# A change to a kernel

A Trainium2 kernel in raw Bass for eight cores. Each change is traced through the code before it is run; then its result is given, and at the end why.

## The inputs

From the reference program:

~~~python
D_MODEL = 1024
BATCH = 1
SEQ = 1024
DEPTH = 1
CHUNK = 64
D_MIX = D_MODEL
D_CONV = D_MIX // 2
CONV_WIDTH = 3
N_HEADS = 8
HEAD_DIM = (D_MIX - D_CONV) // N_HEADS
D_ATTN = N_HEADS * HEAD_DIM
ROT_DIM = HEAD_DIM // 4
ROPE_THETA = 500000.0
IDX_HEADS = 4
IDX_DIM = 64
IDX_ROT_DIM = IDX_DIM // 4
INDEX_TOPK = 256
Q_BLOCK = 128
EPS = 1e-6
SPLIT_SIZES = (
    D_CONV, D_CONV, D_CONV, D_CONV,
    D_ATTN, D_ATTN, D_ATTN, D_ATTN,
    IDX_HEADS * IDX_DIM, IDX_DIM, IDX_HEADS,
)
PROJ_DIM = sum(SPLIT_SIZES)
kernel_name = "hybrid_shortconv_dsa_sandwich"
_drawn_inputs = setup_inputs
def setup_inputs(seed: int = 0) -> dict:
    key = jax.random.key(seed)
    ks = jax.random.split(key, 7)
    x = jax.random.normal(ks[0], (BATCH, SEQ, D_MODEL), jnp.float32)
    norm_pre_g = 1.0 + 0.05 * jax.random.normal(ks[1], (DEPTH, D_MODEL), jnp.float32)
    w_in = jax.random.normal(ks[2], (DEPTH, D_MODEL, PROJ_DIM), jnp.float32) * (D_MODEL ** -0.5)
    conv_w = jax.random.normal(ks[3], (DEPTH, CONV_WIDTH, D_CONV), jnp.float32) * (CONV_WIDTH ** -0.5)
    w_out = jax.random.normal(ks[4], (DEPTH, D_MIX, D_MODEL), jnp.float32) * (D_MIX ** -0.5)
    norm_post_g = 1.0 + 0.05 * jax.random.normal(ks[5], (DEPTH, D_MODEL), jnp.float32)
    return {"x": x, "norm_pre_g": norm_pre_g, "w_in": w_in, "conv_w": conv_w,
            "w_out": w_out, "norm_post_g": norm_post_g}
def setup_inputs(seed=0):
    import zlib
    import numpy as np
    out = dict(_drawn_inputs(seed))
    spreads = {}
    factors = {}
    for name, (base, spread) in spreads.items():
        noise = np.random.default_rng([zlib.crc32(name.encode()), seed]).standard_normal(out[name].shape)
        drawn = base * np.exp(spread * noise) if base else spread * noise
        out[name] = __import__('jax').numpy.asarray(drawn.astype(out[name].dtype))
    for name, factor in factors.items():
        out[name] = (out[name] * factor).astype(out[name].dtype)
    return out
~~~

## The kernel

This version passes the check below. Parts that the changes do not touch are left out, as marked.

~~~python
from contextlib import ExitStack
import numpy as np
import concourse.bass as bass
from concourse import mybir
F32 = mybir.dt.float32
F32R = mybir.dt.float32r
BF16 = mybir.dt.bfloat16
I32 = mybir.dt.int32
I16 = mybir.dt.int16
U16 = mybir.dt.uint16
ALU = mybir.AluOpType
ACT = mybir.ActivationFunctionType
CORES = 8
P = 128
SEQ, DM = 1024, 1024
TILES = SEQ // P
KB = DM // P
HALF = 512
CHUNK = 64
TOPK = 256
HEADS, HD = 8, 64
IH = 4
ROT = 16
RH = ROT // 2
DC = 512
CB = DC // P
TAPS = 3
HALO = TAPS - 1
OWN = P + HALO
IQC = IH * HD + IH
PAIRS = HEADS // 2
BIG = 3.0e38
ADMIT, REFUSE = 3.4028235e38, -3.3895314e38
EPS = 1e-6
SCALE = HD ** -0.5
IDX_SCALE = (HD ** -0.5) * (IH ** -0.5)
BITS = 16
RANK0 = 2.0 * TOPK
WARM_UP = 8
K_UNITS = (0, 1, 6, 7)
Q_BLOCK, H_BLOCK, C_BLOCK, ZA_BLOCK, ZC_BLOCK, B_BLOCK = range(6)
BLOCK_COL = {"q": 4 * DC, "h": 0, "c": 2 * DC, "zc": 3 * DC, "b": DC, "za": 7 * DC}
Q_UNITS = tuple(range(2, 6))
V_UNITS = tuple(range(8, 12))
OWN_UNITS = {0: Q_UNITS, **{b: tuple(range(8 + 4 * b, 12 + 4 * b)) for b in range(1, 6)}}
OUT_UNITS = tuple(range(32, 40))
CONV_UNITS = OWN_UNITS[H_BLOCK] + OWN_UNITS[C_BLOCK]
RING = 5
FIRST_TAIL = V_UNITS[-1] + 2
TAIL_PLACES = (6, 3, 4, 0, 1, 2, 5)
FIRST = 2 * P
def steps(text):
    names = [(word.rstrip(".0123456789"), word) for word in text.split()]
    return [(name, *(int(n) for n in word[len(name):].split(".") if n)) for name, word in names]
SP_STEPS = steps("""w13 w14 w15 w16 w17 w18 w19 w20 w21 w22 w23 w24 w25 w26 w27 w28 w29 w30 w31 w32 w33 w34 w35 w36 w37 xr w38 w39""")
PE_STEPS = steps("""W1.0 W1.1 W1.2 W1.3 W2.0 W2.1 W2.2 W2.3 S0 W3.0 S1 W3.1 S2 T0 W3.2 W3.3 S3 T1 O0 W4.0 S4 W4.1 O1 W4.2 T2 W4.3 S5
T3 W5.0 W5.1 T4 O2 W5.2 O3 W5.3 S6 T5 Y S7 O4 T6 F0 O5 F1 T7 F2 O6 F3 O7 F4 F5 F6 F7""")
ACT_STEPS = steps("""v5 v6 v7 h20 h21 h22 h23 h24 h25 h26 e0 e1 h27 t0 e2 ta h28 t1 o0 h29 e3 h30 o1
h31 t2 h32 tc e4 t3 h33 h34 e5 o2 t4 h35 o3 h36 h37 t5 y e6 o4 h38 t6 e7 o5 t7 h39 o6 o7""")
DVE_STEPS = steps("""v5 v6 v7 hx u m0 m1 m2 p0 ga r0 r1 r2 m3 p1 o0 r3 cv o1 m4 p2 gz m5 p3 r4 r5 o2 p4 o3 gb m6 yq p5 y
r6 m7 o4 p6 o5 r7 p7 o6 o7""")
POOL_UNITS = tuple(range(20, 40))
TASKS = {2: ["Q"], 6: ["H11"], 13: ["R4", "R5"], 14: ["R6", "R7"], 16: ["V0", "B"], 18: ["V1"], 20: ["V2"], 23: ["V3"],
         25: ["K0"], 26: ["K1"], 27: ["V4"], 28: ["K2"], 29: ["K3"]}
V_BANK = (0, 1, 2, 3, 4, 5, 6, 7)
IDX_BANKS = (0, 1, 2)
CONV_BANK = {H_BLOCK: 0, C_BLOCK: 4}
LOGITS = [(h, n) for h in range(IH) for n in range(2)]
def build(nc, t_in, out):
    ctx = ExitStack()
    base = [(nc.sbuf_base + 63) // 64 * 64]
    size = {F32: 4, F32R: 4, BF16: 2, I32: 4}
    def place(name, shape, dt, at=None):
        n = (size[dt] * int(np.prod(shape[1:])) + 31) // 32 * 32
        off = base[0] if at is None else at
        if at is None:
            base[0] += n
        assert off + n <= nc.sbuf_usable_end, (name, off, n, nc.sbuf_usable_end)
        return nc.alloc_sbuf_tensor_at(name, shape, dt, offset=off), off, off + n
    def sem(name):
        return ctx.enter_context(nc.semaphore(name))
    with ctx:
        xh, X, _ = place("xh", [P, KB, SEQ], F32R)
        xl, o_xl, x_end = place("xl", [P, KB, SEQ], F32R)
        xraw, _, _ = place("xraw", [P, KB, SEQ], F32, o_xl)
        KH, o_KH, _ = place("KH", [P, PAIRS, SEQ], F32R)
        KL, o_KL, _ = place("KL", [P, PAIRS, SEQ], F32R)
        rotG, _, _ = place("rotG", [P, SEQ], F32, o_KH + (PAIRS - 1) * 4 * SEQ)
        rotX, _, _ = place("rotX", [P, SEQ], F32, o_KH + (PAIRS - 2) * 4 * SEQ)
        Kf, _, _ = place("Kf", [P, PAIRS, SEQ], F32, o_KL)
        sq, _, e = place("sq", [P, 2, SEQ], F32, o_KL)
        diag, _, _ = place("diag", [P, TILES, P], F32, o_KL)
        sqsum, _, e = place("sqsum", [P, SEQ], F32, e)
        xrow, _, e = place("xrow", [P, DM], F32, e)
        VP, o_V, _ = place("VP", [P, TILES, HEADS, 2, HD], F32R)
        wlo, o_wlo, _ = place("wlo", [P, RING, 2 * HALF], F32R)
        wraw, _, _ = place("wraw", [P, RING, 2 * HALF], F32, o_wlo)
        whi, _, _ = place("whi", [P, RING, 2 * HALF], F32R)
        ident, _, _ = place("ident", [P, P], F32)
        ones, _, _ = place("ones", [P, P], F32)
        rbc, o_rbc, _ = place("rbc", [P, SEQ], F32)
        bias, _, _ = place("bias", [P, SEQ], BF16, o_rbc)
        xo, o_xo, _ = place("xo", [P, 2, KB, P], F32R)
        xoh, xol = xo[:, 0, :, :], xo[:, 1, :, :]
        xg, _, _ = place("xg", [P, KB, OWN], F32)
        rotC, o_rot, _ = place("rotC", [P, SEQ], F32)
        rotS, _, _ = place("rotS", [P, SEQ], F32)
        QTh, _, _ = place("QTh", [P, PAIRS, P], F32R)
        QTl, _, _ = place("QTl", [P, PAIRS, P], F32R)
        key, o_key, _ = place("key", [P, SEQ], F32)
        kd, o_kd, _ = place("kd", [P, SEQ], F32)
        halo_row, _, _ = place("halo_row", [P, DM], F32, o_key)
        sqj, _, _ = place("sqj", [P, DM], F32, o_kd)
        x_first, _, _ = place("x_first", [P, SEQ], F32, o_kd)
        kt, _, _ = place("kt", [P, SEQ], I32, o_kd)
        adm2, _, _ = place("adm2", [P, SEQ], F32, o_kd)
# ... lines 117 to 120 left out
        def small(name, n):
            return place(name, [P, n], F32)[0]
        gp = small("gp", KB)
        taps, _, _ = place("taps", [P, CB, TAPS], F32)
# ... lines 125 to 128 left out
        half_rstd, half_rstd2, halo_rstd2 = small("half_rstd", 1), small("half_rstd2", 1), small("halo_rstd2", 1)
# ... lines 130 to 133 left out
        nmax, rsum, rinv = small("nmax", HEADS), small("rsum", HEADS), small("rinv", HEADS)
        sso, stdo, rstdo = small("sso", 4), small("stdo", 1), small("rstdo", 1)
        r1, r2 = small("r1", HEADS * RH), small("r2", HEADS * RH)
        wi2, _, e = place("wi2", [P, KB, P], F32R, o_V)
        kiraw, _, e = place("kiraw", [P, KB, HD], F32, e)
        iqh, o_iqh, e = place("iqh", [P, KB, IQC], F32R, e)
        iql, o_iql, e = place("iql", [P, KB, IQC], F32R, e)
        sq_third, _, _ = place("sq_third", [P, SEQ], F32, o_iqh)
        squares = (sq[:, 0, :], sq[:, 1, :], sq_third[:])
        iqraw, _, _ = place("iqraw", [P, KB, IQC], F32, o_iql)
        kk, o_kk, e = place("kk", [P, SEQ], F32, e)
        assert e <= o_V + (TILES - 1) * 2 * 4 * DC
        ks, _, _ = place("ks", [P, SEQ], F32, o_KL + (PAIRS - 1) * 4 * SEQ)
        kc, _, _ = place("kc", [P, SEQ], F32, o_kd)
        kiH, _, e = place("kiH", [P, SEQ], F32R, o_V)
        rl, _, e = place("rl", [P, 2, HALF], F32, e)
        adm, _, e = place("adm", [P, SEQ], F32, e)
        qiH, _, e = place("qiH", [P, IH, P], F32R, e)
        qiL, _, e = place("qiL", [P, IH, P], F32R, e)
        iq, _, e = place("iq", [P, (IH + 1) * HD], F32, e)
        last_v = o_V + (TILES - 1) * 2 * 4 * DC
        assert e <= o_kk
        qs, _, _ = place("qs", [P, DC], F32, last_v)
        mE, o_mE, o_mC = place("mE", [P, SEQ], F32, o_V + (TILES - 2) * 2 * 4 * DC)
        junk, _, _ = place("junk", [P, SEQ], BF16, o_mE)
        mC, _, _ = place("mC", [P, SEQ], F32, o_mC)
        Pr, o_Pr, e = place("Pr", [P, 2, SEQ], F32, X)
        PT, o_PT, e = place("PT", [P, 2, TILES, 2, P], F32R, e)
        hT, _, e = place("hT", [P, CB, OWN], F32, e)
        u, _, e = place("u", [P, CB, OWN], F32, e)
        cv, _, e = place("cv", [P, CB, P], F32, e)
        cv1, _, e = place("cv1", [P, CB, P], F32, e)
        cv2, _, e = place("cv2", [P, CB, P], F32, e)
        tz, _, e = place("tz", [P, DC], F32, e)
        gz, _, e = place("gz", [P, DC], F32, e)
        ga, _, e = place("ga", [P, DC], F32, e)
        yc, _, e = place("yc", [P, CB, P], F32, e)
        yf, _, e = place("yf", [P, PAIRS, P], F32, e)
        other, _, e = place("other", [P, 2, P], F32, e)
        yTh, _, e = place("yTh", [P, KB, P], F32R, e)
        yTl, _, e = place("yTl", [P, KB, P], F32R, e)
        assert e <= x_end
        oS, _, e = place("oS", [P, DM], F32, o_Pr)
        sqo, _, e = place("sqo", [P, DM], F32, e)
        xr, _, _ = place("xr", [P, DM], F32, o_xo)
        gP, _, _ = place("gP", [P, DM], F32, o_xo + 4 * DM)
        banks = ctx.enter_context(nc.psum_tensor("banks", [P, 8, HALF], F32))
        pb = [banks[:, b, :] for b in range(8)]
        names = """gp_loaded tables_loaded xo_loaded halo_loaded own_loaded adm_loaded adm2_loaded taps_loaded xr_loaded gP_loaded
            ki_swapped stored consts_ready ident_ready x_hi x_lo wi_hi wi_lo iqw_hi iqw_lo
            w_hi w_lo xg_ready xo_hi xo_lo squares own_squares sq_step first_hi first_lo std_ready rstd_ready own_rstd
            sums_psum diag_ready rbc_psum rbc_ready ki_psum ki_tmp ki_sum ki_raw ki_rope ki_hi ki_lo iq_psum iq_ready iq_rope qiT_psum qi_hi qi_lo
            logit_psum relu_ready key_step cand_ready below_ready search_step kd_ready sel_step bias_ready
            k_half k_psum k_raw k_gathered k_rope k_hi k_lo own_unit own_psum q_ready q_rope qT_psum qT_hi qT_lo v_psum v_unit v_hi v_lo
            r2_built r2_psum r2_ready h_ready u_ready conv_step tz_ready gated y_conv ga_ready s_psum s_masked p_ready t_psum
            t_hi t_lo p_inv ga_scaled o_psum o_other o_step o_summed y_attn gzT_psum yc_hi yc_lo ya_hi ya_lo out_unit out_psum out_sq out_step out_std out_scaled out_ready""".split()
        S = {n: sem(n) for n in names}
        x_loaded = [sem(f"x_loaded{k}") for k in range(KB)]
        x_first_loaded = [sem(f"x_first_loaded{n}") for n in range(2)]
        ki_w_loaded = [sem(f"ki_w_loaded{a}") for a in range(2)]
        iq_w_loaded = [sem(f"iq_w_loaded{a}") for a in range(2)]
        unit_loaded = [sem(f"unit_loaded{a}") for a in range(len(TAIL_PLACES))]
        k_back = [sem(f"k_back{a}") for a in range(PAIRS)]
        def v_parts(t):
            split = VP[:, t, :, :, :].rearrange("p (g r) s d -> p g (r s) d", r=2)
            return split[:, :, 0:4:3, :], split[:, :, 1:3, :]
        def v_psum(t):
            return pb[V_BANK[t]].rearrange("p (g s d) -> p g s d", s=2, d=HD)
        block = ctx.enter_context(nc.Block())
        def released(n):
            if n in K_UNITS:
                half, second = divmod(K_UNITS.index(n), 2)
                return (S["k_psum"], 4 * half + 4) if second else (S["k_half"], half + 1)
            if n in V_UNITS:
                return (S["v_unit"], n - V_UNITS[0] + 1) if n < V_UNITS[-1] else (S["v_psum"], TILES)
            if n in OUT_UNITS:
                return S["out_unit"], n - OUT_UNITS[0] + 1
            b, j = next((b, us.index(n)) for b, us in OWN_UNITS.items() if n in us)
            return (S["own_unit"], 3 * b + j + 1) if j < 3 else (S["own_psum"], b + 1)
        def place_of(n):
            return n % RING if n < FIRST_TAIL else TAIL_PLACES[(n - FIRST_TAIL) % len(TAIL_PLACES)]
        def unit_raw(n):
            a = place_of(n)
            return wraw[:, a, :] if a < RING else more_raw[a - RING][:]
        def unit_lo(n):
            a = place_of(n)
            return wlo[:, a, :] if a < RING else more_lo[a - RING][:]
        def unit_hi(n):
            a = place_of(n)
            return whi[:, a, :] if a < RING else more_hi[a - RING][:]
        def unit_is_hi(n):
            return S["w_hi"], sum(1 for m in range(n + 1) if m not in CONV_UNITS)
        def unit_is_split(n):
            return S["w_lo"], sum(1 for m in range(n + 1) if m not in CONV_UNITS)
        def unit_arrived(n):
            return unit_loaded[place_of(n)], 16 * sum(1 for m in range(n + 1) if place_of(m) == place_of(n))
        @block.sync
        def _(sp):
            def load_unit(n):
                if place_of(n) >= RING and n < FIRST_TAIL + len(TAIL_PLACES):
                    sp.wait_ge(*((S["bias_ready"], 1) if place_of(n) == RING else (S["k_rope"], 3)))
                elif n >= RING:
                    sp.wait_ge(*released(max(m for m in range(n) if place_of(m) == place_of(n))))
                sp.dma_start(unit_raw(n), t_in["units"][n]).then_inc(unit_loaded[place_of(n)], 16)
            def load_x(k):
                sp.dma_start(xraw[:, k, :], t_in["xT"][k]).then_inc(x_loaded[k], 16)
            with nc.allow_non_contiguous_dma(reason="small tables"):
                sp.dma_start(x_first[:, 0:HALF], t_in["xT"][0][:, 0:HALF]).then_inc(x_first_loaded[0], 16)
                sp.dma_start(gp[:], t_in["gains"]).then_inc(S["gp_loaded"], 16)
                sp.dma_start(kiraw[:, 0:4, :], t_in["w_ki"][:, 0:4, :]).then_inc(ki_w_loaded[0], 16)
                sp.dma_start(x_first[:, HALF:SEQ], t_in["xT"][0][:, HALF:SEQ]).then_inc(x_first_loaded[1], 16)
                load_unit(0)
                for k in (1, 2, 3):
# ... lines 247 to 270 left out
                def gather_k(b):
                    sp.wait_ge(S["k_raw"], 2 * b + 2)
                    for r in range(2):
                        to, of = 2 * ROT * b + ROT * r, HD * r
                        sp.dma_start(rotG[to:to + ROT, :], Kf[of:of + ROT, b, :]).then_inc(S["k_gathered"], 16)
                        sp.dma_start(rotX[to:to + RH, :], Kf[of + RH:of + ROT, b, :]).then_inc(S["k_gathered"], 16)
                        sp.dma_start(rotX[to + RH:to + ROT, :], Kf[of:of + RH, b, :]).then_inc(S["k_gathered"], 16)
                def scatter_k(b):
                    sp.wait_ge(S["k_rope"], 3)
                    for r in range(2):
                        of, to = 2 * ROT * b + ROT * r, HD * r
                        sp.dma_start(Kf[to:to + ROT, b, :], rotG[of:of + ROT, :]).then_inc(k_back[b], 16)
# ... lines 283 to 305 left out
        def _(pool):
            g = nc.gpsimd
            g.memset(ident[:], 0.0).then_inc(S["ident_ready"], 1)
            g.memset(ones[:], 1.0)
            g.memset(ss[:], 1.0)
            g.memset(eps[:], EPS)
            g.memset(zero[:], 0.0).then_inc(S["consts_ready"], 1)
            pool.wait_ge(S["ident_ready"], 1)
            g.affine_select(out=ident[:], in_=ident[:], compare_op=ALU.not_equal, fill=1.0, base=0,
                            pattern=[[-1, P]], channel_multiplier=1).then_inc(S["ident_ready"], 1)
            def split_unit(n):
                pool.wait_ge(*unit_is_hi(n))
                g.tensor_tensor(unit_lo(n), unit_raw(n), unit_hi(n).bitcast(F32), ALU.subtract).then_inc(S["w_lo"], 1)
            pool.wait_ge(*unit_is_hi(0))
            g.tensor_tensor(wlo[:, 0, FIRST:], wraw[:, 0, FIRST:], whi[:, 0, FIRST:].bitcast(F32), ALU.subtract).then_inc(S["w_lo"], 1)
            split_unit(1)
            pool.wait_ge(S["xo_loaded"], 16)
            pool.wait_ge(S["gp_loaded"], 16)
            g.tensor_tensor(xg[:], xg[:], gp[:].unsqueeze(2).to_broadcast((P, KB, OWN)), ALU.mult).then_inc(S["xg_ready"], 1)
            pool.wait_ge(S["xo_hi"], 1)
            g.tensor_tensor(xol, xg[:, :, HALO:OWN], xoh.bitcast(F32), ALU.subtract).then_inc(S["xo_lo"], 1)
            def rotate_k():
                pool.wait_ge(S["tables_loaded"], 64)
                pool.wait_ge(S["k_gathered"], 16 * 6 * PAIRS)
                g.tensor_tensor(rotX[:], rotX[:], rotS[:], ALU.mult).then_inc(S["k_rope"], 1)
                g.tensor_tensor(rotG[:], rotG[:], rotC[:], ALU.mult).then_inc(S["k_rope"], 1)
                pool.wait_ge(S["k_rope"], 2)
                g.tensor_tensor(rotG[:], rotG[:], rotX[:], ALU.add).then_inc(S["k_rope"], 1)
            def rest_of_k(b):
                pool.wait_ge(S["k_hi"], b + 1)
                g.tensor_tensor(KL[:, b, :], Kf[:, b, :], KH[:, b, :].bitcast(F32), ALU.subtract).then_inc(S["k_lo"], 1)
            for n in range(2, 11):
                split_unit(n)
            split_unit(11)
            rotate_k()
            for b in range(PAIRS):
                rest_of_k(b)
            for n in POOL_UNITS:
                split_unit(n)
        @block.tensor
        def _(pe):
            mm = nc.tensor.matmul
            def three(acc, lh, ll, rh, rl_, first, last):
                mm(acc, lh, rh, start=first, stop=False)
                mm(acc, lh, rl_, start=False, stop=False)
                return mm(acc, ll, rh, start=False, stop=last)
            def k_job(cb, n, k, unit, kk_):
                wh = unit_hi(unit).rearrange("p (k c) -> p k c", k=4)[:, kk_, (cb % 2) * P:(cb % 2 + 1) * P]
                wl = unit_lo(unit).rearrange("p (k c) -> p k c", k=4)[:, kk_, (cb % 2) * P:(cb % 2 + 1) * P]
                cols = slice(n * HALF, (n + 1) * HALF)
                return three(pb[3 + 2 * (cb % 2) + n], wh, wl, xh[:, k, cols], xl[:, k, cols], k == 0, k == KB - 1)
# ... lines 357 to 397 left out
            def own_unit(b, j, bank):
                n = OWN_UNITS[b][j]
                pe.wait_ge(*unit_is_split(n))
                hi, lo = unit_hi(n), unit_lo(n)
                for kk_ in range(2):
                    k = 2 * j + kk_
                    cols = slice(kk_ * HALF, (kk_ + 1) * HALF)
                    i = three(pb[bank], xoh[:, k, :], xol[:, k, :], hi[:, cols], lo[:, cols], k == 0, k == KB - 1)
                i.then_inc(S["own_unit"] if j < 3 else S["own_psum"], 1)
            def conv_unit(b, j):
                n = OWN_UNITS[b][j]
                pe.wait_ge(*unit_arrived(n))
                for k in (2 * j, 2 * j + 1):
                    for cb in range(CB):
                        cols = slice((k % 2) * HALF + cb * P, (k % 2) * HALF + (cb + 1) * P)
                        i = mm(pb[CONV_BANK[b] + cb][:, 0:OWN], unit_raw(n)[:, cols], xg[:, k, :], start=(k == 0), stop=(k == KB - 1))
                i.then_inc(S["own_unit"] if j < 3 else S["own_psum"], 1)
# ... lines 415 to 480 left out
            for kind, *at in PE_STEPS:
                a = at[0] if at else None
                if kind == "W":
# ... lines 484 to 490 left out
                    if a == ZC_BLOCK and j == 0:
                        pe.wait_ge(S["gated"], 1)
                    if a == B_BLOCK and j == 0:
                        pe.wait_ge(S["gated"], 2)
                    if a in CONV_BANK:
                        conv_unit(a, j)
                    else:
                        own_unit(a, j, 7)
                if kind == "S":
                    b0 = 5 * (a % 2)
                    blk, r = a // 2, HD * (a % 2)
                    if a == 0:
                        pe.wait_ge(S["qT_lo"], 1)
                    if a < 2:
                        pe.wait_ge(S["u_ready"] if a else S["h_ready"], 1)
                    pe.wait_ge(S["k_lo"], a // 2 + 1)
                    if a >= 2:
                        pe.wait_ge(S["s_masked"], a - 1)
                    for n in range(2):
                        cols = slice(n * HALF, (n + 1) * HALF)
                        i = three(pb[b0 + n], QTh[r:r + HD, blk, :], QTl[r:r + HD, blk, :], KH[r:r + HD, blk, cols], KL[r:r + HD, blk, cols], True, True)
                    i.then_inc(S["s_psum"], 1)
                if kind == "T":
                    pe.wait_ge(S["p_ready"], a + 1)
                    if a == 0:
                        pe.wait_ge(S["h_ready"], 1)
                    for hf in range(2):
                        if a >= 1:
                            pe.wait_ge(S["t_lo"], a)
                        for jj in range(4):
                            j = 4 * hf + jj
                            i = nc.tensor.transpose(pb[2 + hf][:, jj * P:(jj + 1) * P], Pr[:, a % 2, j * P:(j + 1) * P], ident[:])
                        i.then_inc(S["t_psum"], 1)
                if kind == "O":
                    pe.wait_ge(S["t_lo"], a + 1)
                    if a % 2:
                        pe.wait_ge(S["o_summed"], a)
                    elif a:
                        pe.wait_ge(S["y_attn"], a // 2)
                    else:
                        pe.wait_ge(S["u_ready"], 1)
                        pe.wait_ge(S["v_lo"], TILES)
                    for j in range(TILES):
                        i = mm(pb[4][:, 0:2 * P], VP[:, j, a, :, :].rearrange("p s d -> p (s d)"),
                               PT[:, a % 2, j, :, :].rearrange("p s r -> p (s r)"), start=(j == 0), stop=(j == TILES - 1))
                    if a % 2:
                        pe.wait_ge(S["ga_scaled"], a + 1)
                        i = nc.tensor.transpose(pb[4][:, 2 * P:3 * P], ga[:, (a // 2) * P:(a // 2 + 1) * P], ident[:])
                    i.then_inc(S["o_psum"], 1)
                if kind == "Y":
                    pe.wait_ge(S["gated"], 3)
                    for b in range(CB):
                        i = nc.tensor.transpose(pb[7][:, b * P:(b + 1) * P], gz[:, b * P:(b + 1) * P], ident[:])
# ... lines 544 to 558 left out
        def _(act):
            A = nc.scalar.activation
            def round_unit(n):
                act.wait_ge(*unit_arrived(n))
                A(unit_hi(n), unit_raw(n), ACT.Copy).then_inc(S["w_hi"], 1)
            nc.scalar.preload_act_table(ACT.Sqrt)
            act.wait_ge(S["gp_loaded"], 16)
            def round_ki(a):
                act.wait_ge(ki_w_loaded[a], 16)
                A(wi2[:, 4 * a:4 * a + 4, 0:HD], kiraw[:, 4 * a:4 * a + 4, :], ACT.Copy).then_inc(S["wi_hi"], 1)
# ... lines 569 to 664 left out
            def count(step, src):
                act.wait_ge(S["cand_ready"], step + 1 + (step >= BITS))
                A(junk[:, HALF:SEQ], src, ACT.Sign, scale=-1.0, bias=cand[:], accum_out=below[:]).then_inc(S["below_ready"], 1)
# ... lines 668 to 682 left out
            for kind, *at in ACT_STEPS:
# ... lines 684 to 698 left out
                if kind == "t":
                    if a >= 2:
                        act.wait_ge(S["o_psum"], a - 1)
                    act.wait_ge(S["t_psum"], 2 * a + 2)
                    A(PT[:, a % 2, :, 0, :], banks[:, 2:4, :].rearrange("p b (j s) -> p (b j) s", s=P), ACT.Copy).then_inc(S["t_hi"], 1)
                if kind == "o":
                    r, o = HD * (a % 2), HD * (1 - a % 2)
                    act.wait_ge(S["o_psum"], a + 1)
                    if a >= 2:
                        act.wait_ge(S["o_summed"], a - 1)
                    A(other[r:r + HD, 0, :], pb[4][o:o + HD, 0:P], ACT.Copy).then_inc(S["o_other"], 1)
                if kind == "y":
                    act.wait_ge(S["y_conv"], 1)
                    A(yTh[:, 0:CB, :], yc[:], ACT.Copy).then_inc(S["yc_hi"], 1)
            nc.scalar.preload_act_table(ACT.Sqrt)
            act.wait_ge(S["t_lo"], HEADS)
            act.wait_ge(S["ya_lo"], PAIRS)
            for n in range(2):
                act.wait_ge(S["out_psum"], n + 1)
                A(sqo[:, n * HALF:(n + 1) * HALF], pb[n], ACT.Square, accum_out=sso[:, n:n + 1]).then_inc(S["out_sq"], 1)
            act.wait_ge(S["out_step"], 1)
            A(stdo[:], sso[:, 2:3], ACT.Sqrt, bias=eps[:], scale=1.0 / DM).then_inc(S["out_std"], 1)
            act.wait_ge(S["out_ready"], 2)
            nc.scalar.dma_start(out[:, HALF:DM], oS[:, HALF:DM]).then_inc(S["stored"], 16)
        @block.vector
        def _(dve):
            V = nc.vector
# ... lines 726 to 740 left out
            def rest_of_ki(a):
                dve.wait_ge(S["wi_hi"], a + 1)
                V.tensor_tensor(wi2[:, 4 * a:4 * a + 4, HD:P], kiraw[:, 4 * a:4 * a + 4, :], wi2[:, 4 * a:4 * a + 4, 0:HD].bitcast(F32), ALU.subtract).then_inc(S["wi_lo"], 1)
            def rest_of_x(k, raw, cols):
                return V.scalar_tensor_tensor(xl[:, k, cols], raw, gp[:, k:k + 1], xh[:, k, cols].bitcast(F32), ALU.mult, ALU.subtract)
# ... lines 746 to 791 left out
            def scale_k(j):
                b, n = divmod(j, 2)
                cols = slice(n * HALF, (n + 1) * HALF)
                dve.wait_ge(S["k_psum"], j + 1)
                if j == 0:
                    dve.wait_ge(S["rbc_psum"], 2)
                    dve.wait_ge(S["own_squares"], 2)
                V.tensor_tensor(Kf[:, b, cols], pb[3 + 2 * (b % 2) + n], rbc[:, cols], ALU.mult).then_inc(S["k_raw"], 1)
            def rest_of_v(t):
                hi, lo = v_parts(t)
                dve.wait_ge(S["v_hi"], t + 1)
                for s in range(2):
                    i = V.scalar_tensor_tensor(lo[:, :, s, :], v_psum(t)[:, :, s, :], rstd[:, t:t + 1], hi[:, :, s, :].bitcast(F32), ALU.mult, ALU.subtract)
                i.then_inc(S["v_lo"], 1)
# ... lines 806 to 825 left out
            V.tensor_scalar(r2_diag[:, HALO:OWN], ident[:], own, own, ALU.mult, ALU.mult).then_inc(S["r2_built"], 1)
            V.tensor_scalar(r2_diag[:, 0:HALO], ident[:, 0:HALO], halo_rstd2[:], None, ALU.mult).then_inc(S["r2_built"], 1)
# ... lines 828 to 830 left out
            KEY_STEP = S["key_step"]
# ... lines 832 to 847 left out
            def task(s):
                if s[0] == "R":
                    scale_k(int(s[1:]))
                if s[0] == "V":
                    rest_of_v(int(s[1:]))
                if s[0] == "Q":
                    dve.wait_ge(S["qT_hi"], 1)
                    V.tensor_tensor(QTl[:].rearrange("p b s -> p (b s)"), pb[7], QTh[:].bitcast(F32).rearrange("p b s -> p (b s)"), ALU.subtract).then_inc(S["qT_lo"], 1)
            SM = S["search_step"]
# ... lines 857 to 893 left out
            dve.wait_ge(S["below_ready"], 2 * BITS + 1)
            V.tensor_scalar(need[:], mC[:, SEQ - 1:SEQ], below[:], 0.5, ALU.add, ALU.mult).then_inc(st, 1)
            dve.wait_ge(st, at + 3)
            V.scalar_tensor_tensor(mE[:], mC[:], need[:], mE[:], ALU.is_le, ALU.mult).then_inc(st, 1)
            dve.wait_ge(st, at + 4)
            V.scalar_tensor_tensor(mE[:], key[:], cand[:], mE[:], ALU.is_le, ALU.subtract).then_inc(st, 1)
            dve.wait_ge(st, at + 5)
            dve.wait_ge(S["adm2_loaded"], 16)
            V.scalar_tensor_tensor(bias[:], mE[:], -BIG, adm2[:], ALU.mult, ALU.min).then_inc(S["bias_ready"], 1)
            CS = S["conv_step"]
            for kind, *at in DVE_STEPS:
                a = at[0] if at else None
                if kind == "v":
                    rest_of_v(a)
                if kind == "hx":
                    dve.wait_ge(S["own_psum"], H_BLOCK + 1)
                    dve.wait_ge(S["r2_ready"], 1)
                    V.tensor_tensor(hT[:], banks[:, 0:CB, 0:OWN], r2b[:].unsqueeze(1).to_broadcast((P, CB, OWN)), ALU.mult).then_inc(S["h_ready"], 1)
                if kind == "u":
                    dve.wait_ge(S["own_psum"], C_BLOCK + 1)
                    dve.wait_ge(S["h_ready"], 1)
                    V.tensor_tensor(u[:], banks[:, CB:2 * CB, 0:OWN], hT[:], ALU.mult).then_inc(S["u_ready"], 1)
                if kind == "cv":
                    dve.wait_ge(S["taps_loaded"], 16)
                    dve.wait_ge(S["u_ready"], 1)
                    for tap, to in ((2, cv), (1, cv1), (0, cv2)):
                        V.tensor_tensor(to[:], u[:, :, tap:tap + P], taps[:, :, tap:tap + 1].to_broadcast((P, CB, P)), ALU.mult).then_inc(CS, 1)
                    dve.wait_ge(CS, 2)
                    V.tensor_tensor(cv[:], cv[:], cv1[:], ALU.add).then_inc(CS, 1)
                    dve.wait_ge(CS, 4)
                    V.tensor_tensor(cv[:], cv[:], cv2[:], ALU.add).then_inc(CS, 1)
                if kind == "ga":
                    dve.wait_ge(S["tz_ready"], 1)
                    V.scalar_tensor_tensor(ga[:], tz[:], 1.0, pb[7], ALU.add, ALU.mult).then_inc(S["gated"], 1)
                    dve.wait_ge(S["gated"], 1)
                    V.tensor_scalar(ga[:], ga[:], half_rstd[:], None, ALU.mult).then_inc(S["ga_ready"], 1)
                if kind == "gz":
                    dve.wait_ge(S["tz_ready"], 2)
                    V.scalar_tensor_tensor(gz[:], tz[:], 1.0, pb[7], ALU.add, ALU.mult).then_inc(S["gated"], 1)
                if kind == "gb":
                    dve.wait_ge(S["own_psum"], B_BLOCK + 1)
                    dve.wait_ge(S["gated"], 2)
                    V.scalar_tensor_tensor(gz[:], pb[7], half_rstd2[:], gz[:], ALU.mult, ALU.mult).then_inc(S["gated"], 1)
                if kind == "m":
                    b0 = 5 * (a % 2)
                    dve.wait_ge(S["s_psum"], a + 1)
                    if a == 0:
                        dve.wait_ge(S["bias_ready"], 1)
                    if a >= 2:
                        dve.wait_ge(S["t_psum"], 2 * (a - 1))
                    V.tensor_tensor_reduce(Pr[:, a % 2, :], banks[:, b0:b0 + 2, :].rearrange("p b s -> p (b s)"), bias[:],
                                           -SCALE, BIG, ALU.add, ALU.min, nmax[:, a:a + 1]).then_inc(S["s_masked"], 1)
                if kind == "r":
                    mine = slice(a * HD, (a + 1) * HD)
                    dve.wait_ge(S["p_ready"], a + 1)
                    V.reciprocal(rinv[:, a:a + 1], rsum[:, a:a + 1]).then_inc(S["p_inv"], 1)
                    dve.wait_ge(S["ga_ready"], 1)
                    dve.wait_ge(S["p_inv"], a + 1)
                    V.tensor_scalar(ga[:, mine], ga[:, mine], rinv[:, a:a + 1], None, ALU.mult).then_inc(S["ga_scaled"], 1)
                if kind == "p":
                    dve.wait_ge(S["t_hi"], a + 1)
                    V.tensor_tensor(PT[:, a % 2, :, 1, :], banks[:, 2:4, :].rearrange("p b (j s) -> p (b j) s", s=P),
                                    PT[:, a % 2, :, 0, :].bitcast(F32), ALU.subtract).then_inc(S["t_lo"], 1)
                if kind == "o":
                    rows = slice(HD * (a % 2), HD * (a % 2) + HD)
                    pair = a // 2
                    dve.wait_ge(S["o_other"], a + 1)
                    V.tensor_tensor(other[rows, 1, :], pb[4][rows, 0:P], other[rows, 0, :], ALU.add).then_inc(S["o_step"], 1)
                    dve.wait_ge(S["o_step"], a + 1)
                    V.tensor_tensor(yf[rows, pair, :], pb[4][rows, P:2 * P], other[rows, 1, :], ALU.add).then_inc(S["o_summed"], 1)
                    if a % 2:
                        dve.wait_ge(S["o_summed"], a + 1)
                        V.tensor_tensor(yf[:, pair, :], yf[:, pair, :], pb[4][:, 2 * P:3 * P], ALU.mult).then_inc(S["y_attn"], 1)
                        dve.wait_ge(S["y_attn"], pair + 1)
                        V.tensor_copy(yTh[:, 4 + pair, :], yf[:, pair, :]).then_inc(S["ya_hi"], 1)
                        dve.wait_ge(S["ya_hi"], pair + 1)
                        V.tensor_tensor(yTl[:, 4 + pair, :], yf[:, pair, :], yTh[:, 4 + pair, :].bitcast(F32), ALU.subtract).then_inc(S["ya_lo"], 1)
                if kind == "yq":
                    dve.wait_ge(S["gzT_psum"], 1)
                    dve.wait_ge(CS, 5)
                    V.tensor_tensor(yc[:].rearrange("p b s -> p (b s)"), pb[7], cv[:].rearrange("p b s -> p (b s)"), ALU.mult).then_inc(S["y_conv"], 1)
                if kind == "y":
                    dve.wait_ge(S["yc_hi"], 1)
                    V.tensor_tensor(yTl[:, 0:CB, :], yc[:], yTh[:, 0:CB, :].bitcast(F32), ALU.subtract).then_inc(S["yc_lo"], 1)
            dve.wait_ge(S["gP_loaded"], 16)
            dve.wait_ge(S["xr_loaded"], 16)
            for n in range(2):
                cols = slice(n * HALF, (n + 1) * HALF)
                dve.wait_ge(S["out_sq"], n + 1)
                if n == 1:
                    V.tensor_tensor(sso[:, 2:3], sso[:, 0:1], sso[:, 1:2], ALU.add).then_inc(S["out_step"], 1)
                V.tensor_tensor(oS[:, cols], pb[n], gP[:, cols], ALU.mult).then_inc(S["out_scaled"], 1)
            dve.wait_ge(S["out_std"], 1)
# ... lines 987 to 992 left out
def kernel(x, norm_pre_g, w_in, conv_w, w_out, norm_post_g):
# ... lines 994 to 1009 left out
    units = keys[0] + blocks[0] + keys[1] + [u for b in blocks[1:] for u in b]
# ... lines 1011 to 1032 left out
    aps = {n: nc.dram_tensor(n, a.shape, mybir.dt.from_np(a.dtype), kind="ExternalInput").ap() for n, a in maps[0].items()}
    out = nc.dram_tensor("out", (P, DM), F32, kind="ExternalOutput").ap()
# ... lines 1035 to 1038 left out
~~~

## The check

Each version is built for the chip and then run in the instruction-level simulator with its race detector on. The run must end, and the outputs must be finite and agree with the reference within bounds. A version can fail by a data race, a semaphore race, a deadlock, NaN or inf, wrong values, a read of memory that it has not written, or a refusal by the build. The simulator fills memory that was never written with NaN and refuses most reads of bytes that still belong to an earlier tile.

## Change 1, to the kernel above

~~~diff
--- before.py
+++ after.py
@@ -46,22 +46,25 @@
 OUT_UNITS = tuple(range(32, 40))
 CONV_UNITS = OWN_UNITS[H_BLOCK] + OWN_UNITS[C_BLOCK]
 RING = 5
-FIRST_TAIL = V_UNITS[-1] + 2
-TAIL_PLACES = (6, 3, 4, 0, 1, 2, 5)
+FIRST_TAIL = CONV_UNITS[-1] + 1
+CONV_PLACES = (2, 3, 4, 0)
+TAIL_PLACES = (6, 1, 5, 2, 3, 4, 0)
 FIRST = 2 * P
 def steps(text):
     names = [(word.rstrip(".0123456789"), word) for word in text.split()]
     return [(name, *(int(n) for n in word[len(name):].split(".") if n)) for name, word in names]
-SP_STEPS = steps("""w13 w14 w15 w16 w17 w18 w19 w20 w21 w22 w23 w24 w25 w26 w27 w28 w29 w30 w31 w32 w33 w34 w35 w36 w37 xr w38 w39""")
-PE_STEPS = steps("""W1.0 W1.1 W1.2 W1.3 W2.0 W2.1 W2.2 W2.3 S0 W3.0 S1 W3.1 S2 T0 W3.2 W3.3 S3 T1 O0 W4.0 S4 W4.1 O1 W4.2 T2 W4.3 S5
-T3 W5.0 W5.1 T4 O2 W5.2 O3 W5.3 S6 T5 Y S7 O4 T6 F0 O5 F1 T7 F2 O6 F3 O7 F4 F5 F6 F7""")
-ACT_STEPS = steps("""v5 v6 v7 h20 h21 h22 h23 h24 h25 h26 e0 e1 h27 t0 e2 ta h28 t1 o0 h29 e3 h30 o1
-h31 t2 h32 tc e4 t3 h33 h34 e5 o2 t4 h35 o3 h36 h37 t5 y e6 o4 h38 t6 e7 o5 t7 h39 o6 o7""")
-DVE_STEPS = steps("""v5 v6 v7 hx u m0 m1 m2 p0 ga r0 r1 r2 m3 p1 o0 r3 cv o1 m4 p2 gz m5 p3 r4 r5 o2 p4 o3 gb m6 yq p5 y
-r6 m7 o4 p6 o5 r7 p7 o6 o7""")
+SP_STEPS = steps("""w13 w20 w14 w15 w16 w17 w18 w19 w21 w22 w23 w24 w25 w26 w27 w28 w29 w30 w31 w32 w33 w34 w35 w36 w37 xr w38 w39""")
+PE_STEPS = steps("""W1.0 W1.1 W1.2 W1.3 W2.0 W2.1 W2.2 W2.3 S0 W3.0 W3.1 T0 W3.2 S1 T1 W3.3 O0 W4.0 T2 W4.1 O1 S2 T3 W4.2 O2 W4.3 T4 O3
+W5.0 S3 T5 W5.1 O4 W5.2 T6 O5 W5.3 T7 Y O6 F0 O7 F1 F2 F3 F4 F5 F6 F7""")
+ACT_STEPS = steps("""v5 v6 v7 h21 h22 h23 h24 e0 e1 h25 t0 h26 e2 h27 t1 ta g0 o0 h28 e3 t2 g1 h29 o1 e4 t3 g2 h30 e5
+o2 tc t4 g3 h31 o3 e6 h32 t5 g4 e7 o4 h33 t6 g5 o5 h34 t7 g6 h35 o6 g7 h36 o7 h37 h38 h39""")
+DVE_STEPS = steps("""v5 v6 v7 hx u m0 m1 p0 r0 r1 m2 p1 ga o0 m3 p2 r2 r3 o1 m4 p3 m5 o2 gz p4 r4 r5 o3 m6 p5 m7 o4 p6 r6 r7 o5
+gb p7 yq o6 o7""")
 POOL_UNITS = tuple(range(20, 40))
+CONV_AFTER = 27
 TASKS = {2: ["Q"], 6: ["H11"], 13: ["R4", "R5"], 14: ["R6", "R7"], 16: ["V0", "B"], 18: ["V1"], 20: ["V2"], 23: ["V3"],
-         25: ["K0"], 26: ["K1"], 27: ["V4"], 28: ["K2"], 29: ["K3"]}
+         25: ["K0"], 26: ["K1"], 27: ["V4"], 28: ["K2"], 29: ["K3"],
+         30: ["H20"]}
 V_BANK = (0, 1, 2, 3, 4, 5, 6, 7)
 IDX_BANKS = (0, 1, 2)
 CONV_BANK = {H_BLOCK: 0, C_BLOCK: 4}
@@ -95,7 +98,8 @@
         VP, o_V, _ = place("VP", [P, TILES, HEADS, 2, HD], F32R)
         wlo, o_wlo, _ = place("wlo", [P, RING, 2 * HALF], F32R)
         wraw, _, _ = place("wraw", [P, RING, 2 * HALF], F32, o_wlo)
-        whi, _, _ = place("whi", [P, RING, 2 * HALF], F32R)
+        whi, o_whi, _ = place("whi", [P, RING, 2 * HALF], F32R)
+        whi_raw, _, _ = place("whi_raw", [P, RING, 2 * HALF], F32, o_whi)
         ident, _, _ = place("ident", [P, P], F32)
         ones, _, _ = place("ones", [P, P], F32)
         rbc, o_rbc, _ = place("rbc", [P, SEQ], F32)
@@ -167,7 +171,6 @@
         tz, _, e = place("tz", [P, DC], F32, e)
         gz, _, e = place("gz", [P, DC], F32, e)
         ga, _, e = place("ga", [P, DC], F32, e)
-        yc, _, e = place("yc", [P, CB, P], F32, e)
         yf, _, e = place("yf", [P, PAIRS, P], F32, e)
         other, _, e = place("other", [P, 2, P], F32, e)
         yTh, _, e = place("yTh", [P, KB, P], F32R, e)
@@ -185,7 +188,7 @@
             sums_psum diag_ready rbc_psum rbc_ready ki_psum ki_tmp ki_sum ki_raw ki_rope ki_hi ki_lo iq_psum iq_ready iq_rope qiT_psum qi_hi qi_lo
             logit_psum relu_ready key_step cand_ready below_ready search_step kd_ready sel_step bias_ready
             k_half k_psum k_raw k_gathered k_rope k_hi k_lo own_unit own_psum q_ready q_rope qT_psum qT_hi qT_lo v_psum v_unit v_hi v_lo
-            r2_built r2_psum r2_ready h_ready u_ready conv_step tz_ready gated y_conv ga_ready s_psum s_masked p_ready t_psum
+            r2_built r2_psum r2_ready h_ready u_ready conv_step tz_ready gated y_conv s_psum s_masked p_ready t_psum
             t_hi t_lo p_inv ga_scaled o_psum o_other o_step o_summed y_attn gzT_psum yc_hi yc_lo ya_hi ya_lo out_unit out_psum out_sq out_step out_std out_scaled out_ready""".split()
         S = {n: sem(n) for n in names}
         x_loaded = [sem(f"x_loaded{k}") for k in range(KB)]
@@ -193,6 +196,7 @@
         ki_w_loaded = [sem(f"ki_w_loaded{a}") for a in range(2)]
         iq_w_loaded = [sem(f"iq_w_loaded{a}") for a in range(2)]
         unit_loaded = [sem(f"unit_loaded{a}") for a in range(len(TAIL_PLACES))]
+        second_loaded = [sem(f"second_loaded{a}") for a in range(RING)]
         k_back = [sem(f"k_back{a}") for a in range(PAIRS)]
         def v_parts(t):
             split = VP[:, t, :, :, :].rearrange("p (g r) s d -> p g (r s) d", r=2)
@@ -211,9 +215,15 @@
             b, j = next((b, us.index(n)) for b, us in OWN_UNITS.items() if n in us)
             return (S["own_unit"], 3 * b + j + 1) if j < 3 else (S["own_psum"], b + 1)
         def place_of(n):
+            if n in CONV_UNITS:
+                return CONV_PLACES[CONV_UNITS.index(n) // 2]
             return n % RING if n < FIRST_TAIL else TAIL_PLACES[(n - FIRST_TAIL) % len(TAIL_PLACES)]
+        def in_hi_half(n):
+            return n in CONV_UNITS and CONV_UNITS.index(n) % 2 == 1
         def unit_raw(n):
             a = place_of(n)
+            if in_hi_half(n):
+                return whi_raw[:, a, :]
             return wraw[:, a, :] if a < RING else more_raw[a - RING][:]
         def unit_lo(n):
             a = place_of(n)
@@ -226,15 +236,18 @@
         def unit_is_split(n):
             return S["w_lo"], sum(1 for m in range(n + 1) if m not in CONV_UNITS)
         def unit_arrived(n):
-            return unit_loaded[place_of(n)], 16 * sum(1 for m in range(n + 1) if place_of(m) == place_of(n))
+            if in_hi_half(n):
+                return second_loaded[place_of(n)], 16
+            return unit_loaded[place_of(n)], 16 * sum(1 for m in range(n + 1) if place_of(m) == place_of(n) and not in_hi_half(m))
         @block.sync
         def _(sp):
             def load_unit(n):
                 if place_of(n) >= RING and n < FIRST_TAIL + len(TAIL_PLACES):
                     sp.wait_ge(*((S["bias_ready"], 1) if place_of(n) == RING else (S["k_rope"], 3)))
                 elif n >= RING:
-                    sp.wait_ge(*released(max(m for m in range(n) if place_of(m) == place_of(n))))
-                sp.dma_start(unit_raw(n), t_in["units"][n]).then_inc(unit_loaded[place_of(n)], 16)
+                    before = CONV_UNITS[0] if n in CONV_UNITS else n
+                    sp.wait_ge(*released(max(m for m in range(before) if place_of(m) == place_of(n))))
+                sp.dma_start(unit_raw(n), t_in["units"][n]).then_inc(unit_arrived(n)[0], 16)
             def load_x(k):
                 sp.dma_start(xraw[:, k, :], t_in["xT"][k]).then_inc(x_loaded[k], 16)
             with nc.allow_non_contiguous_dma(reason="small tables"):
@@ -340,8 +353,20 @@
             rotate_k()
             for b in range(PAIRS):
                 rest_of_k(b)
+            def convolve():
+                done = S["conv_step"]
+                pool.wait_ge(S["taps_loaded"], 16)
+                pool.wait_ge(S["u_ready"], 1)
+                for tap, to in ((2, cv), (1, cv1), (0, cv2)):
+                    g.tensor_tensor(to[:], u[:, :, tap:tap + P], taps[:, :, tap:tap + 1].to_broadcast((P, CB, P)), ALU.mult).then_inc(done, 1)
+                pool.wait_ge(done, 2)
+                g.tensor_tensor(cv[:], cv[:], cv1[:], ALU.add).then_inc(done, 1)
+                pool.wait_ge(done, 4)
+                g.tensor_tensor(cv[:], cv[:], cv2[:], ALU.add).then_inc(done, 1)
             for n in POOL_UNITS:
                 split_unit(n)
+                if n == CONV_AFTER:
+                    convolve()
         @block.tensor
         def _(pe):
             mm = nc.tensor.matmul
@@ -497,19 +522,19 @@
                     else:
                         own_unit(a, j, 7)
                 if kind == "S":
-                    b0 = 5 * (a % 2)
-                    blk, r = a // 2, HD * (a % 2)
                     if a == 0:
                         pe.wait_ge(S["qT_lo"], 1)
-                    if a < 2:
-                        pe.wait_ge(S["u_ready"] if a else S["h_ready"], 1)
-                    pe.wait_ge(S["k_lo"], a // 2 + 1)
-                    if a >= 2:
-                        pe.wait_ge(S["s_masked"], a - 1)
+                        pe.wait_ge(S["u_ready"], 1)
+                    pe.wait_ge(S["k_lo"], a + 1)
+                    if a >= 1:
+                        pe.wait_ge(S["s_masked"], 2 * a)
                     for n in range(2):
                         cols = slice(n * HALF, (n + 1) * HALF)
-                        i = three(pb[b0 + n], QTh[r:r + HD, blk, :], QTl[r:r + HD, blk, :], KH[r:r + HD, blk, cols], KL[r:r + HD, blk, cols], True, True)
-                    i.then_inc(S["s_psum"], 1)
+                        for q, k, first, last in ((QTh, KH, True, False), (QTh, KL, False, False), (QTl, KH, False, True)):
+                            for half in range(2):
+                                r = HD * half
+                                i = mm(pb[5 * half + n], q[r:r + HD, a, :], k[r:r + HD, a, cols], start=first, stop=last)
+                    i.then_inc(S["s_psum"], 2)
                 if kind == "T":
                     pe.wait_ge(S["p_ready"], a + 1)
                     if a == 0:
@@ -523,10 +548,8 @@
                         i.then_inc(S["t_psum"], 1)
                 if kind == "O":
                     pe.wait_ge(S["t_lo"], a + 1)
-                    if a % 2:
+                    if a:
                         pe.wait_ge(S["o_summed"], a)
-                    elif a:
-                        pe.wait_ge(S["y_attn"], a // 2)
                     else:
                         pe.wait_ge(S["u_ready"], 1)
                         pe.wait_ge(S["v_lo"], TILES)
@@ -535,6 +558,8 @@
                                PT[:, a % 2, j, :, :].rearrange("p s r -> p (s r)"), start=(j == 0), stop=(j == TILES - 1))
                     if a % 2:
                         pe.wait_ge(S["ga_scaled"], a + 1)
+                        if a > 1:
+                            pe.wait_ge(S["y_attn"], a // 2)
                         i = nc.tensor.transpose(pb[4][:, 2 * P:3 * P], ga[:, (a // 2) * P:(a // 2 + 1) * P], ident[:])
                     i.then_inc(S["o_psum"], 1)
                 if kind == "Y":
@@ -707,9 +732,11 @@
                     if a >= 2:
                         act.wait_ge(S["o_summed"], a - 1)
                     A(other[r:r + HD, 0, :], pb[4][o:o + HD, 0:P], ACT.Copy).then_inc(S["o_other"], 1)
-                if kind == "y":
-                    act.wait_ge(S["y_conv"], 1)
-                    A(yTh[:, 0:CB, :], yc[:], ACT.Copy).then_inc(S["yc_hi"], 1)
+                if kind == "g":
+                    mine = slice(a * HD, (a + 1) * HD)
+                    act.wait_ge(S["gated"], 1)
+                    act.wait_ge(S["p_inv"], 2 * a + 2)
+                    A(ga[:, mine], ga[:, mine], ACT.Copy, scale=rinv[:, a:a + 1]).then_inc(S["ga_scaled"], 1)
             nc.scalar.preload_act_table(ACT.Sqrt)
             act.wait_ge(S["t_lo"], HEADS)
             act.wait_ge(S["ya_lo"], PAIRS)
@@ -900,7 +927,6 @@
             dve.wait_ge(st, at + 5)
             dve.wait_ge(S["adm2_loaded"], 16)
             V.scalar_tensor_tensor(bias[:], mE[:], -BIG, adm2[:], ALU.mult, ALU.min).then_inc(S["bias_ready"], 1)
-            CS = S["conv_step"]
             for kind, *at in DVE_STEPS:
                 a = at[0] if at else None
                 if kind == "v":
@@ -913,20 +939,9 @@
                     dve.wait_ge(S["own_psum"], C_BLOCK + 1)
                     dve.wait_ge(S["h_ready"], 1)
                     V.tensor_tensor(u[:], banks[:, CB:2 * CB, 0:OWN], hT[:], ALU.mult).then_inc(S["u_ready"], 1)
-                if kind == "cv":
-                    dve.wait_ge(S["taps_loaded"], 16)
-                    dve.wait_ge(S["u_ready"], 1)
-                    for tap, to in ((2, cv), (1, cv1), (0, cv2)):
-                        V.tensor_tensor(to[:], u[:, :, tap:tap + P], taps[:, :, tap:tap + 1].to_broadcast((P, CB, P)), ALU.mult).then_inc(CS, 1)
-                    dve.wait_ge(CS, 2)
-                    V.tensor_tensor(cv[:], cv[:], cv1[:], ALU.add).then_inc(CS, 1)
-                    dve.wait_ge(CS, 4)
-                    V.tensor_tensor(cv[:], cv[:], cv2[:], ALU.add).then_inc(CS, 1)
                 if kind == "ga":
                     dve.wait_ge(S["tz_ready"], 1)
                     V.scalar_tensor_tensor(ga[:], tz[:], 1.0, pb[7], ALU.add, ALU.mult).then_inc(S["gated"], 1)
-                    dve.wait_ge(S["gated"], 1)
-                    V.tensor_scalar(ga[:], ga[:], half_rstd[:], None, ALU.mult).then_inc(S["ga_ready"], 1)
                 if kind == "gz":
                     dve.wait_ge(S["tz_ready"], 2)
                     V.scalar_tensor_tensor(gz[:], tz[:], 1.0, pb[7], ALU.add, ALU.mult).then_inc(S["gated"], 1)
@@ -944,12 +959,10 @@
                     V.tensor_tensor_reduce(Pr[:, a % 2, :], banks[:, b0:b0 + 2, :].rearrange("p b s -> p (b s)"), bias[:],
                                            -SCALE, BIG, ALU.add, ALU.min, nmax[:, a:a + 1]).then_inc(S["s_masked"], 1)
                 if kind == "r":
-                    mine = slice(a * HD, (a + 1) * HD)
                     dve.wait_ge(S["p_ready"], a + 1)
                     V.reciprocal(rinv[:, a:a + 1], rsum[:, a:a + 1]).then_inc(S["p_inv"], 1)
-                    dve.wait_ge(S["ga_ready"], 1)
-                    dve.wait_ge(S["p_inv"], a + 1)
-                    V.tensor_scalar(ga[:, mine], ga[:, mine], rinv[:, a:a + 1], None, ALU.mult).then_inc(S["ga_scaled"], 1)
+                    dve.wait_ge(S["p_inv"], 2 * a + 1)
+                    V.tensor_scalar(rinv[:, a:a + 1], rinv[:, a:a + 1], half_rstd[:], None, ALU.mult).then_inc(S["p_inv"], 1)
                 if kind == "p":
                     dve.wait_ge(S["t_hi"], a + 1)
                     V.tensor_tensor(PT[:, a % 2, :, 1, :], banks[:, 2:4, :].rearrange("p b (j s) -> p (b j) s", s=P),
@@ -963,18 +976,20 @@
                     V.tensor_tensor(yf[rows, pair, :], pb[4][rows, P:2 * P], other[rows, 1, :], ALU.add).then_inc(S["o_summed"], 1)
                     if a % 2:
                         dve.wait_ge(S["o_summed"], a + 1)
-                        V.tensor_tensor(yf[:, pair, :], yf[:, pair, :], pb[4][:, 2 * P:3 * P], ALU.mult).then_inc(S["y_attn"], 1)
+                        V.tensor_tensor(yTh[:, 4 + pair, :], yf[:, pair, :], pb[4][:, 2 * P:3 * P], ALU.mult).then_inc(S["ya_hi"], 1)
+                        V.tensor_tensor(pb[4][:, 3 * P:4 * P], yf[:, pair, :], pb[4][:, 2 * P:3 * P], ALU.mult).then_inc(S["y_attn"], 1)
                         dve.wait_ge(S["y_attn"], pair + 1)
-                        V.tensor_copy(yTh[:, 4 + pair, :], yf[:, pair, :]).then_inc(S["ya_hi"], 1)
                         dve.wait_ge(S["ya_hi"], pair + 1)
-                        V.tensor_tensor(yTl[:, 4 + pair, :], yf[:, pair, :], yTh[:, 4 + pair, :].bitcast(F32), ALU.subtract).then_inc(S["ya_lo"], 1)
+                        V.tensor_tensor(yTl[:, 4 + pair, :], pb[4][:, 3 * P:4 * P], yTh[:, 4 + pair, :].bitcast(F32), ALU.subtract).then_inc(S["ya_lo"], 1)
                 if kind == "yq":
                     dve.wait_ge(S["gzT_psum"], 1)
-                    dve.wait_ge(CS, 5)
-                    V.tensor_tensor(yc[:].rearrange("p b s -> p (b s)"), pb[7], cv[:].rearrange("p b s -> p (b s)"), ALU.mult).then_inc(S["y_conv"], 1)
-                if kind == "y":
+                    dve.wait_ge(S["conv_step"], 5)
+                    flat_cv = cv[:].rearrange("p b s -> p (b s)")
+                    V.tensor_tensor(yTh[:, 0:CB, :].rearrange("p b s -> p (b s)"), pb[7], flat_cv, ALU.mult).then_inc(S["yc_hi"], 1)
+                    V.tensor_tensor(pb[7], pb[7], flat_cv, ALU.mult).then_inc(S["y_conv"], 1)
                     dve.wait_ge(S["yc_hi"], 1)
-                    V.tensor_tensor(yTl[:, 0:CB, :], yc[:], yTh[:, 0:CB, :].bitcast(F32), ALU.subtract).then_inc(S["yc_lo"], 1)
+                    dve.wait_ge(S["y_conv"], 1)
+                    V.tensor_tensor(yTl[:, 0:CB, :].rearrange("p b s -> p (b s)"), pb[7], yTh[:, 0:CB, :].bitcast(F32).rearrange("p b s -> p (b s)"), ALU.subtract).then_inc(S["yc_lo"], 1)
             dve.wait_ge(S["gP_loaded"], 16)
             dve.wait_ge(S["xr_loaded"], 16)
             for n in range(2):
~~~

### Trace

1. Hunks in order.
- Constants: FIRST_TAIL 13→20; units 12..19 take places 2,2,3,3,4,4,0,0; tail places and step lists change; H20 becomes a task.
- whi_raw aliases whi; yc and ga_ready go; second_loaded arrives.
- place_of, unit_raw, unit_arrived and load_unit follow the new places.
- The convolution moves to Pool after split 27.
- S handles a head pair, on banks 0,1 and 5,6, with s_psum += 2.
- O waits change for bank 4, and y_attn moves in front of the transpose.
- ACT g scales ga; r folds half_rstd into rinv.
- o uses pb[4][3P:4P] as scratch; yq uses pb[7] as scratch.

2. Conv places. Old residents: 7 in place 2, 8 in 3, 9 in 4, 10 in 0, 11 in 1. With `before = CONV_UNITS[0]`, 12 and 13 wait k_psum 8, 14 and 15 v_unit 1, 16 and 17 v_unit 2, 18 and 19 v_unit 3. Each is a PE read of both halves of its place, so writing the whi half is covered. Odd units signal second_loaded once, to 16.

3. Tail places: 20→6, 21→1, 22→5, 23→2, 24→3, 25→4, 26→0, 27→6. Unit 23 waits released(13) = own_unit 5, which covers 12 as well. Unit 24 waits own_psum 2, 25 own_unit 8, 26 own_psum 3, 27 own_unit 10. At the end, 38 waits own_psum 6 and 39 out_unit 1. unit_arrived(23) counts 2,7,12,23 = 64, with 13 excluded; four DMAs raise it. These agree.

4. Is H20 early enough to harm place 6? Its load waits k_rope 3, and K3 at step 29 comes before it. The placement of more_hi and part of `task` are left out, so no guess is made. The w_hi order remains 0..11, 20, 21...

5. S. Head 2a has rows 0..63 and banks 0,1; head 2a+1 has rows 64..127 and banks 5,6. The row tiles run concurrently but in different banks. S1 waits s_masked 2, S3 waits 6. m0 needs s_psum 1 and m1 needs 2; the last matmul gives both, and matmuls finish in program order. k_lo a+1 is the pair count. S0 waits u_ready, so banks 0..7 have been read.

6. Deadlock, first heads. ACT h21..h24 need v_psum 8, bias_ready, own_unit 5 and own_psum 2, all before S0. DVE m0 m1 p0; PE T0 needs e0; t0 follows h25 (own_unit 8). r0 r1 need e0 e1. m2 needs S1, behind W3.2. p1 needs t1, behind h27 (own_unit 10). ta needs W3.3, ga follows, g0 needs gated 1 and p_inv 2, O0 leads to o0. This moves.

7. Middle. m3, e3, T2, p2, r2, r3; O1 needs ga_scaled 2, so g1 with p_inv 4 from r1. S2 needs s_masked 4. m5 needs t_psum 8 from T3. gz needs tc after o2, and W4.3 stands before T4. W5.0 needs gated 2. O3 needs g3, which ACT issues before o3. All are served.

8. End. m7 needs t_psum 12 from T5; gb needs W5.3, before T7; p7 needs t7; Y needs gated 3, then yq. g7 follows o6, O7 needs ga_scaled 8. h36 needs own_unit 17. No cycle in the printed lines.

9. r and g. Reciprocal a raises p_inv to 2a+1, and the in-place multiply waits for that and raises 2a+2, which g awaits. ga × rinv × half_rstd equals the former product. An ACTIVATE takes a [P,1] scale.

10. Pool convolve. It waits taps_loaded and u_ready; three multiplies bring conv_step to 3. The first add waits 2, covering cv and cv1; the second waits 4, covering cv2 and the first add. All operands are in SBUF. yq waits 5.

11. yq. The yTh product reads pb[7], then pb[7] is overwritten by the same engine, as fp32 with one PSUM input. The subtraction waits yc_hi and y_conv. Values hold.

12. Bank 4, head 1. DVE o1 issues, after `then_inc(S["o_summed"], 1)` brings it to 2, three more instructions:
- `V.tensor_tensor(yTh[:, 4 + pair, :], yf[:, pair, :], pb[4][:, 2 * P:3 * P], ...)`, a read of bank 4;
- `V.tensor_tensor(pb[4][:, 3 * P:4 * P], ...)`, a read and a write of bank 4;
- the yTl subtraction, reading pb[4][:, 3P:4P].
Does PE O2 wait for them? Its waits are `t_lo` 3 (from p2, which precedes o1 on DVE) and, now, `if a: pe.wait_ge(S["o_summed"], a)` = 2. The former y_attn 1 is gone for even a.

13. So O2's matmuls into pb[4][:, 0:2P] may run beside all three DVE instructions. W4.2 before O2 awaits unit 26 only, T3 awaits p_ready 4 and t_lo 3, and S2 awaits s_masked 4: none follows the tail of o1. The bytes are disjoint (0:256 against 256:512), yet bank and all four quadrants are the same. The Trainium skill's PSUM page states that a TensorE write and a VectorE access in one bank × quadrant collide even at disjoint columns, and that accesses must be ordered by bank.

14. Other pairs. O4 waits o_summed 4 and t_lo 5. Is t_lo 5 after o3? DVE has p4 before o3, so no. O6 waits o_summed 6 and t_lo 7; p6 is before o5, but Y awaits gated 3 from gb, after o5. PE stands at Y before O6, so O6 is ordered. O2 and O4 stay open.

15. Does the new y_attn wait close it? It stands under `if a % 2`, before the transpose of O3, after O2 has already run. For bytes it is enough: 2P:3P has been read, and 3P:4P is only touched by DVE. O2's first matmul with start clears bits, not data. Hence values would come right if only bytes counted; the bank conflict is the open issue.

16. Weighing. Places, counts, step order and arithmetic close. The one fault found is bank 4 in O2 and O4 against the tail of o1 and o3, where the y_attn wait was taken off. It needs a detector that goes by bank; the check names bank conflicts among races. With byte tracking alone the version would pass. The forecast is a data race, met first at O2.

Verdict before the run: it fails with a data race (chance of passing: 40 in 100).

### Result

The version failed with a data race.

~~~text
PsumBankConflict: PSUM bank conflict (core 0): PE WRITE(banks) and the earlier DVE WRITE(banks) both use PSUM bank 4, partitions 0-31, and nothing orders them: the earlier instruction is DVE instruction #254 and engine PE is only synchronized with DVE instructions through #252.
Prior Instruction I-2340 : DVE TensorTensor out=[dt.float32@banks_set+2432:[[4096, 128], [1, 128]]] in=[dt.float32@yf_149_set:[[512, 128], [1, 128]], dt.float32@banks_set+2304:[[4096, 128], [1, 128]]] op=AluOpType.mult  update:S[y_attn]++1
Current Instruction I-1222 :  PE Matmult wait:S[o_summed]>=2 out=[dt.float32@banks_set+2048:[[4096, 128], [1, 256]]] in=[dt.float32r@PT_140_set:[[4096, 128], [1, 256]], dt.float32r@VP_61_set+256:[[8192, 128], [1, 128]]] start_tensor_calc=True stop_tensor_calc=False tile_size=(128, 128) tile_position=(0, 0) 
~~~

## Trying a fix

Steps 12 to 14 found this. DVE #252 is the `o_summed` add; #254 is the `y_attn` product, offset 2432 = 2048 + 3P, and PE's write is O2. The `yTl` subtraction also reads bank 4, so O2, O4 and O6 need `ya_lo`.

~~~diff
--- before.py
+++ after.py
@@ -549,6 +549,8 @@
                 if kind == "O":
                     pe.wait_ge(S["t_lo"], a + 1)
-                    if a:
+                    if a % 2:
                         pe.wait_ge(S["o_summed"], a)
+                    elif a:
+                        pe.wait_ge(S["ya_lo"], a // 2)
                     else:
                         pe.wait_ge(S["u_ready"], 1)
~~~

`ya_lo` a // 2 is raised by DVE's last access to bank 4 for the preceding pair, and `o_summed` a comes before it. The tail of o1, o3 or o5 waits only on DVE itself, so no cycle is added. Odd heads follow a single `o_summed` add and need no more. Space and counts stay. The remaining risk is a later fault, likely in left-out lines such as the F steps or the producer of `half_rstd`; it weighs little. Chance of passing: 85 in 100.

The patched version passed the check.

The run confirms that the bank conflict is gone and that no other fault that the check finds hid behind it; the patched version was not run on a chip. It cures the fault and gives up the overlap of O2 and O4 with the tails of o1 and o3. "O2, O4 and O6 need `ya_lo`" is false for O6: Y's wait for `gated` 3, from gb after o5, already orders it. The `y_attn` wait before odd transposes is now redundant.

## Why change 1 failed

The rule goes by bank × quadrant, as the message and the Trainium skill's PSUM page have it, so disjoint columns do not protect. Before the change, even heads waited `y_attn`, raised by the last access to bank 4 in the tail.

A chip would be harmed if the accesses overlap, likely because `o_summed` releases PE just before the tail: the page gives status 1004, wrong reads and mostly dropped VectorE writes.

The trace in hindsight. The forecast before change 1 was right, and steps 12 and 13 decided it. One clause is false: step 16 says that "the check names bank conflicts among races", but the check as printed names only a data race and a semaphore race, and says nothing of banks. The result settles step 16's doubt, "It needs a detector that goes by bank": it does. Step 14 named O4 against o3 as the same fault; the run stopped earlier, so that pair is not shown by the failing run, and the patched version orders it, since O4 waits `ya_lo` 2. Step 14 is also right that Y orders O6. Step 4 left H20 open on left-out lines of `task`; the patched version keeps that hunk and passes.

To carry over. When new instructions are put after the increment that hands a PSUM bank to another engine, or a later wait is replaced by an earlier one, list every remaining access to that bank after the awaited increment, and compare by bank and quadrant, even where the columns are disjoint.
